# A change to a kernel

A Trainium2 kernel in Tile. Each change is traced through the code before it is run; then its result is given, and at the end why.

## The inputs

From the reference program:

~~~python
D_MODEL = 1024
BATCH = 1
SEQ = 1024
DEPTH = 1
N_NSA_HEADS = 8
NSA_KV_GROUPS = 2
NSA_HEAD_DIM = 64
CMP_LEN = 32
CMP_STRIDE = 16
CMP_HIDDEN = 256
SLC_BLOCK = 64
SLC_TOP_N = 16
WINDOW = 512
N_MLA_HEADS = 8
MLA_NOPE_DIM = 64
MLA_ROPE_DIM = 32
MLA_V_DIM = 64
MLA_Q_LORA = 256
MLA_KV_LORA = 128
ROPE_THETA = 10000.0
MIX_WIDTH = N_NSA_HEADS * NSA_HEAD_DIM + N_MLA_HEADS * MLA_V_DIM
D_FF = -(-8 * D_MODEL // (3 * 256)) * 256
D_PLE = 256
QBLK = 128
ALPHA = (2 * DEPTH) ** 0.25
BETA = (8 * DEPTH) ** -0.25
LN_EPS = 1e-5
RMS_EPS = 1e-6
NEG_INF = -1e30
FORCE_SCORE = 1e6
NSA_KV_W = NSA_KV_GROUPS * NSA_HEAD_DIM
IN_SPLITS = (N_NSA_HEADS * NSA_HEAD_DIM, NSA_KV_W, NSA_KV_W, NSA_KV_W, NSA_KV_W, NSA_KV_W, NSA_KV_W,
             3 * N_NSA_HEADS, MLA_Q_LORA, MLA_KV_LORA, MLA_ROPE_DIM)
D_IN = sum(IN_SPLITS)
kernel_name = 'hybrid_nsa_mla_deepnorm_block'
_first_inputs = setup_inputs
_narrow_inputs = setup_inputs
~~~

The reference program's inputs, by name, type and shape:

~~~text
x: float32 [1, 1024, 1024]
p: float32 [1, 1, 1024, 256]
w_in: float32 [1, 1024, 1720]
w_ck1: float32 [1, 2048, 256]
w_ck2: float32 [1, 256, 64]
pos_ck: float32 [1, 32, 64]
w_cv1: float32 [1, 2048, 256]
w_cv2: float32 [1, 256, 64]
pos_cv: float32 [1, 32, 64]
mla_q_norm: float32 [1, 256]
w_uq: float32 [1, 256, 768]
mla_kv_norm: float32 [1, 128]
w_ukv: float32 [1, 128, 1024]
w_out: float32 [1, 1024, 1024]
ln1_g: float32 [1, 1024]
ln1_b: float32 [1, 1024]
w_up: float32 [1, 1024, 5632]
w_down: float32 [1, 2816, 1024]
ln2_g: float32 [1, 1024]
ln2_b: float32 [1, 1024]
w_ple_gate: float32 [1, 1024, 1024]
w_ple: float32 [1, 256, 1024]
ln3_g: float32 [1, 1024]
ln3_b: float32 [1, 1024]
~~~

## The kernel

This version passes the check below. Parts that the changes do not touch are left out, as marked.

~~~python
import math
import numpy as np
import concourse.bass as bass
import concourse.tile as tile
from concourse import mybir
F32 = mybir.dt.float32
F32R = mybir.dt.float32r
AF = mybir.ActivationFunctionType
OP = mybir.AluOpType
PSUM = bass.MemoryType.PSUM
T = 1024
D = 1024
KT = D // 128
NB = T // 128
DH = 64
NCMP = 63
CSTEP = 16
HID = 256
WIN = 512
FF = 2816
NF = FF // 128
QL = 256
HM = 8
QKD = 96
ALPHA = 2.0 ** 0.25
LN_EPS = 1e-5
RMS_EPS = 1e-6
BIG = 1e33
LOWEST = 1e30
GELU_C = math.sqrt(2.0 / math.pi)
SLOTS = 43
HALVES = 8
PVLAG = 2
LAGS = (2, 2, 2)
SLOT = 64 + T
def f(ap):
    return ap.bitcast(F32)
def build(tc, A, out, dbg=None, stop=None):
    with tc.tile_pool(name="sb", bufs=1) as sb, tc.manual_schedule():
        body(tc, sb, A, out, dbg, stop)
def body(tc, sb, A, out, dbg, stop):
    nc = tc.nc
    pe, act, dve, pool = nc.tensor, nc.scalar, nc.vector, nc.gpsimd
    def dump(name, ap):
        if dbg is not None and name in dbg:
            nc.sync.dma_start(dbg[name], f(ap) if ap.dtype == F32R else ap)
    def slot(dt=F32, n=SLOT):
        return sb.tile([128, SLOT], dt, name="b", tag="b", bufs=SLOTS)[:, :n]
    def hslot(dt=F32, n=512):
        return sb.tile([128, 512], dt, name="h", tag="h", bufs=HALVES)[:, :n]
    def small(shape, tag, bufs, dt=F32):
        return sb.tile(shape, dt, name=tag, tag=tag, bufs=bufs)
    psum = {}
    def banks_of(n):
        if psum:
            psum["pool"].release()
            psum.clear()
        if n:
            psum["pool"] = tc.alloc_tile_pool(name="ps", bufs=1, space=PSUM, reuse_waits="tile")
            psum["n"] = n
    def bank():
        return psum["pool"].tile([128, 512], F32, name="p", tag="p", bufs=psum["n"])
    banks_of(8)
    def hi_lo(h, l, x, eng="act"):
        if eng == "act":
            act.activation(h, x, AF.Copy)
        else:
            pool.tensor_scalar(h, x, 1.0, 1.0, op0=OP.mult, op1=OP.mult)
        dve.tensor_sub(l, x, f(h))
    def mm3(ps, ah, al, bh, bl, start, stop):
        pe.matmul(ps, ah, bh, start=start, stop=False)
        pe.matmul(ps, ah, bl, start=False, stop=False)
        pe.matmul(ps, al, bh, start=False, stop=stop)
    def load_small(name, shape):
        t = sb.tile(shape, F32, name=name)
        nc.sync.dma_start(t, A[name])
        return t
    items = []
    for k in range(0, KT, 2):
        items += [(("x", k), A["xT"][k], T, "act"),
                  (("B", k), A["wB"][:, k:k + 2, :].rearrange("p k n -> p (k n)"), 768, "pool"),
                  (("x", k + 1), A["xT"][k + 1], T, "act")]
    for k in range(0, KT, 2):
        items.append((("A", k), A["wA"][:, k:k + 2, :].rearrange("p k n -> p (k n)"), 624, "pool"))
    def proj_item(ct):
        items.append((("T", ct), A["wT"][ct].rearrange("p k n -> p (k n)"), 1024, "pool"))
    for ct in (6, 7):
        proj_item(ct)
    for i, nm in enumerate(("k", "v")):
        for j in range(0, CSTEP, 4):
            items.append(((nm, j), A[f"wc{nm}1"][:, j:j + 4, :].rearrange("p j n -> p (j n)"), 1024, "pool"))
    proj_item(4)
    for nm in ("k", "v"):
        items.append(((nm, "2"), A[f"wc{nm}2"].rearrange("p k n -> p (k n)"), 256, "pool"))
    for ct in (5, 0, 1, 2, 3):
        proj_item(ct)
    for k in range(2):
        items.append((("uq", k), A["wuq"][:, k, :], 768, "pool"))
    items.append((("ukv", 0), A["wukv"], 1024, "pool"))
    for k in range(KT):
        items.append((("out", k), A["wout"][k], D, "pool"))
    for i in range(NF):
        items += [(("up", i, j), A["wup"][i, :, j, :], D, "pool") for j in range(2)]
        if i % 2 and i > 1:
            items[-1:-1] = [(("down", i - 3 + j), A["wdown"][i - 3 + j], D, "pool") for j in range(2)]
    items += [(("down", NF - 2 + j), A["wdown"][NF - 2 + j], D, "pool") for j in range(2)]
    for k in range(2):
        items.append((("p", k), A["pT"][k], T, "pool"))
        items.append((("ple", k), A["wple"][k], D, "pool"))
    for k in range(KT):
        items.append((("gate", k), A["wgate"][k], D, "pool"))
    where = {it[0]: i for i, it in enumerate(items)}
    assert len(where) == len(items)
    raw, parts = {}, {}
    at = {"dma": 0, "split": 0, "limit": where[("uq", 0)]}
    def fetch(to):
        while at["dma"] < min(to, at["limit"]):
            key, src, n, eng = items[at["dma"]]
            raw[key] = slot(n=n)
            step = n if key[0] != "x" else 512
            for c in range(0, n, step):
                nc.sync.dma_start(raw[key][:, c:c + step], src[:, c:c + step])
            at["dma"] += 1
    def split(to):
        fetch(to)
        while at["split"] < min(to, at["limit"]):
            key, src, n, eng = items[at["split"]]
            r = raw.pop(key)
            h, l = slot(F32R, n), slot(F32R, n)
            step = n if key[0] != "x" else 512
            for c in range(0, n, step):
                hi_lo(h[:, c:c + step], l[:, c:c + step], r[:, c:c + step], eng)
            parts[key] = (h, l)
            at["split"] += 1
    def get(key, ahead=1, dma=3):
        i = where[key] + 1
        split(i + ahead)
        fetch(i + dma)
        return parts.pop(key)
    fetch(6)
    ident = sb.tile([128, 128], F32, name="ident")
    half = sb.tile([128, 1], F32, name="half")
    gate = sb.tile([128, NB, 24], F32, name="gate")
    kpe = sb.tile([128, NB, 32], F32, name="kpe")
    rstd = sb.tile([128, 2, NB, 2], F32, name="rstd")
    dve.memset(half, -0.5)
    X = {}
    def natural(tag, n, evac, first):
        banks = [bank() for _ in range(NB)]
        for kk in range(0, KT, 2):
            if first:
                X[kk] = get(("x", kk), 3, 9)
                X[kk + 1] = get(("x", kk + 1), 3, 9)
            wh, wl = get((tag, kk))
            for k in (kk, kk + 1):
                c = slice((k - kk) * n, (k - kk + 1) * n)
                for tb in range(NB):
                    ts = slice(tb * 128, tb * 128 + 128)
                    mm3(banks[tb][:, :n], X[k][0][:, ts], X[k][1][:, ts], wh[:, c], wl[:, c],
                        k == 0, k == KT - 1)
                    if k == KT - 1:
                        evac(tb, banks[tb])
    lat = [slot(n=768).rearrange("p (t n) -> p t n", t=2) for _ in range(NB // 2)]
    def evac_b(tb, ps):
        t = lat[tb // 2][:, tb % 2, :]
        if tb % 2:
            act.activation(t, ps[:, :384], AF.Copy)
        else:
            dve.tensor_copy(t, ps[:, :384])
# ... lines 170 to 172 left out
    def rms():
        for tb in range(NB):
            sq = hslot(n=QL)
            t = lat[tb // 2][:, tb % 2, :]
            act.activation(sq, t[:, :QL], AF.Square, scale=1.0 / 16.0, accum_out=rstd[:, 0, tb, 0:1])
            act.activation(sq[:, :128], t[:, QL:], AF.Square, accum_out=rstd[:, 0, tb, 1:2])
        dve.tensor_scalar(rstd[:, 0, :, 0], rstd[:, 0, :, 0], 1.0, RMS_EPS, op0=OP.mult, op1=OP.add)
        dve.tensor_scalar(rstd[:, 0, :, 1], rstd[:, 0, :, 1], 1.0 / 128, RMS_EPS, op0=OP.mult, op1=OP.add)
        pool.tensor_tensor(rstd[:, 1, :, :], rstd[:, 0, :, :],
                           half.rearrange("p (a b) -> p a b", a=1).to_broadcast([128, NB, 2]), op=OP.pow)
    VV = [[slot(F32R, T).rearrange("p (t b a d) -> p t b a d", t=4, b=2, a=2) for _ in range(2)] for g in range(2)]
    kg = hslot().rearrange("p (t n) -> p t n", t=NB)
    def evac_a(tb, ps):
        v = ps[:, :256].rearrange("p (b g d) -> p b g d", b=2, g=2)
        V = [VV[g][tb // 4][:, tb % 4] for g in range(2)]
        for g in range(2):
            act.activation(V[g][:, :, 0, :], v[:, :, g, :], AF.Copy)
        act.activation(kg[:, tb, :56], ps[:, 256:312], AF.Copy)
        for g in range(2):
            dve.tensor_sub(V[g][:, :, 1, :], v[:, :, g, :], f(V[g][:, :, 0, :]))
    natural("A", 312, evac_a, False)
    def gates_rope():
        act.activation(gate, kg[:, :, 32:56], AF.Exp, scale=-1.0)
        t = hslot().rearrange("p (a t d) -> p a t d", a=2, t=NB)
        dve.tensor_mul(t[:, 0, :, :], kg[:, :, :32], cs[:, :, :32])
        dve.tensor_mul(t[:, 1, :, :16], kg[:, :, 16:32], cs[:, :, 32:48])
        dve.tensor_mul(t[:, 1, :, 16:], kg[:, :, :16], cs[:, :, 48:])
        dve.tensor_add(kpe, t[:, 0, :, :], t[:, 1, :, :])
        dve.tensor_scalar(gate, gate, 1.0, None, op0=OP.add)
        dve.reciprocal(gate, gate)
    QS = [None] * 8
    KS = [[None, None], [None, None]]
    KW = [[None, None], [None, None]]
    KC2 = [None, None]
    def evac_q(ct, hf, ps):
        ts = slice(hf * 512, hf * 512 + 512)
        for o in (0, 1):
            h = 2 * ct + o
            if hf == 0:
                QS[h] = slot(F32R, T)
            sc = -0.125 * 2.0 ** (h + 1)
            r = slice(64 * o, 64 * o + 64)
            r2 = slice(64 - 64 * o, 128 - 64 * o)
            act.activation(QS[h][r, ts], ps[r, :], AF.Copy, scale=sc)
            dve.scalar_tensor_tensor(QS[h][r2, ts], ps[r, :], sc, f(QS[h][r, ts]),
                                     op0=OP.mult, op1=OP.subtract)
    def evac_k(K, off):
        def go(ct, hf, ps):
            ts = slice(off + hf * 512, off + hf * 512 + 512)
            for g in (0, 1):
                if hf == 0:
                    K[g] = [slot(F32R, off + T), slot(F32R, off + T)]
                r = slice(64 * g, 64 * g + 64)
                r2 = slice(64 - 64 * g, 128 - 64 * g)
                h, l = K[g]
                act.activation(h[r, ts], ps[r, :], AF.Copy)
                dve.tensor_sub(l[r, ts], ps[r, :], f(h[r, ts]))
                act.activation(h[r2, ts], ps[r, :], AF.Copy)
                dve.tensor_sub(l[r2, ts], ps[r, :], f(h[r, ts]))
        return go
    def evac_c(i):
        def go(ct, hf, ps):
            if hf == 0:
                KC2[i] = slot(n=T).rearrange("p (g u) -> p g u", g=2)
            us = slice(hf * 256, hf * 256 + 256)
            for g in (0, 1):
                src = ps[64 * g:64 * g + 64, :].rearrange("p (u two) -> p two u", two=2)
                for par in (0, 1):
                    dst = KC2[i][64 * par:64 * par + 64, g, us]
                    if par:
                        dve.tensor_copy(dst, src[:, par, :])
                    else:
                        act.activation(dst, src[:, par, :], AF.Copy)
        return go
    def proj_t(ct, evac):
        wh, wl = get(("T", ct))
        for hf in range(2):
            ps = bank()
            ts = slice(hf * 512, hf * 512 + 512)
            for k in range(KT):
                c = slice(k * 128, k * 128 + 128)
                mm3(ps, wh[:, c], wl[:, c], X[k][0][:, ts], X[k][1][:, ts], k == 0, k == KT - 1)
            evac(ct, hf, ps)
    N2 = 2 * NCMP
    cpos = [load_small(n, [128, CSTEP]) for n in ("posk", "posv")]
    VC = sb.tile([64, 2, 2, DH], F32R, name="VC")
    blks = {}
    def comp_blk(i, j0):
        js = slice(j0, j0 + 4)
        blk, bh, bl = slot(n=4 * N2), slot(F32R, 4 * N2), slot(F32R, 4 * N2)
        b4 = blk.rearrange("p (j g c) -> p j g c", j=4, g=2)
        for g in range(2):
            base = KC2[i][:, g, :]
            src = bass.AP(tensor=base.tensor, offset=base.offset + j0,
                          ap=[base.ap[0], [1, 4], [8, NCMP]])
            dve.tensor_tensor(b4[:, :, g, :], src,
                              cpos[i][:, js].rearrange("p (j o) -> p j o", o=1).to_broadcast([128, 4, NCMP]),
                              op=OP.add)
        hi_lo(bh, bl, blk, "act")
        blks[i, j0] = bh, bl
    def comp_mm(i):
        ph = [bank(), bank()]
        for j0 in range(0, CSTEP, 4):
            if j0 + 4 < CSTEP:
                comp_blk(i, j0 + 4)
            elif i == 0:
                comp_blk(1, 0)
            wh, wl = get(("kv"[i], j0))
            bh, bl = blks.pop((i, j0))
            for j in range(4):
                bs = slice(j * N2, j * N2 + N2)
                for m in range(2):
                    ms = slice(j * HID + m * 128, j * HID + m * 128 + 128)
                    mm3(ph[m][:, :N2], wh[:, ms], wl[:, ms], bh[:, bs], bl[:, bs],
                        j0 + j == 0, j0 + j == CSTEP - 1)
        return ph
    def comp_act(ph):
        gl, hh, hl = slot(n=256), slot(F32R, 256), slot(F32R, 256)
        gl4 = gl.rearrange("p (m g c) -> p m g c", m=2, g=2)
        pool.memset(gl, 0.0)
        for m in range(2):
            u = hslot(n=4 * N2).rearrange("p (a n) -> p a n", a=4)
            p = ph[m][:, :N2]
            act.activation(u[:, 0, :], p, AF.Square)
            dve.tensor_scalar(u[:, 1, :], u[:, 0, :], 0.044715 * GELU_C, GELU_C, op0=OP.mult, op1=OP.add)
            dve.tensor_mul(u[:, 2, :], p, u[:, 1, :])
            act.activation(u[:, 3, :], u[:, 2, :], AF.Tanh)
            dve.tensor_scalar(u[:, 3, :], u[:, 3, :], 0.5, 0.5, op0=OP.mult, op1=OP.add)
            dve.tensor_mul(gl4[:, m, :, :NCMP], u[:, 3, :].rearrange("p (g c) -> p g c", g=2),
                           p.rearrange("p (g c) -> p g c", g=2))
        hi_lo(hh, hl, gl, "act")
        return hh, hl
    proj_t(6, evac_c(0))
    proj_t(7, evac_c(1))
    comp_blk(0, 0)
    phk = comp_mm(0)
    phv = comp_mm(1)
    hk = comp_act(phk)
    hv = comp_act(phv)
    proj_t(4, evac_k(KS, 64))
    (hh, hl), (w2h, w2l) = hk, get(("k", "2"))
    pk = bank()
    for m in range(2):
        s = slice(m * 128, m * 128 + 128)
        mm3(pk[:, :128], w2h[:, s], w2l[:, s], hh[:, s], hl[:, s], m == 0, m == 1)
    for g in range(2):
        act.activation(KS[g][0][:, :64], pk[:, g * 64:g * 64 + 64], AF.Copy)
        dve.tensor_sub(KS[g][1][:, :64], pk[:, g * 64:g * 64 + 64], f(KS[g][0][:, :64]))
    (hh, hl), (w2h, w2l) = hv, get(("v", "2"))
    pv = bank()
    for g in range(2):
        for m in range(2):
            a = slice(m * 128 + g * 64, m * 128 + g * 64 + 64)
            b = slice(m * 128, m * 128 + 64)
            mm3(pv[:64, g * 64:g * 64 + 64], hh[:, a], hl[:, a], w2h[:, b], w2l[:, b], m == 0, m == 1)
    for g in range(2):
        act.activation(VC[:, g, 0, :], pv[:64, g * 64:g * 64 + 64], AF.Copy)
        dve.tensor_sub(VC[:, g, 1, :], pv[:64, g * 64:g * 64 + 64], f(VC[:, g, 0, :]))
    proj_t(5, evac_k(KW, 0))
    gates_rope()
    rms()
    Ds = slot(n=T)
    nc.sync.dma_start(Ds, A["Ds"])
    Dw = slot(n=WIN + 128)
    nc.sync.dma_start(Dw, A["Dw"])
    Dc = load_small("Dc", [128, 120])
    for ct in range(4):
        proj_t(ct, evac_q)
    X.clear()
    banks_of(4)
    MX = {}
    def mix_tile(part, tb):
        if (part, tb // 2) not in MX:
            MX[part, tb // 2] = slot(n=T).rearrange("p (t k q) -> p t k q", t=2, k=4)
        return MX[part, tb // 2][:, tb % 2]
    def fused(W, ps, bias, scale, m):
        dve.tensor_tensor_reduce(out=W, in0=ps, in1=bias, op0=OP.add, op1=OP.min, scale=scale, scalar=LOWEST,
                                 accum_out=m)
    def qk_mm(ps, terms, c0, c1):
        for i, (q, k) in enumerate(terms):
            pe.matmul(ps, q, k[:, c0:c1], start=i == 0, stop=i == len(terms) - 1)
    def scores(W, n, terms, head, bias, scale, st, hbias=None):
        S = psum["pool"].tile([128, 2, 512], F32, name="s", tag="s", bufs=2)
        nch = 1 if head + n <= 512 else 2
        w = n // nch
        if head + w > 512:
            pc = bank()
            qk_mm(pc[:, :head], terms, 0, head)
            ph, off = pc[:, :head], 0
        else:
            ph, off = S[:, 0, :head], head
        for c in range(nch):
            if c == 0 and off:
                qk_mm(S[:, 0, :off + w], terms, 0, head + w)
            else:
                qk_mm(S[:, c, off:off + w], terms, head + c * w, head + c * w + w)
        if head:
            fused(W[:, :head], ph, hbias, scale, st[:, 0:1])
        m = st[:, 1:2] if head else st[:, 0:1]
        if nch == 1:
            fused(W[:, head:head + n], S[:, 0, off:off + w], bias, scale, m)
        else:
            fused(W[:, head:head + n].rearrange("p (c w) -> p c w", c=2), S[:, :, off:off + w],
                  bias.rearrange("p (c w) -> p c w", c=2), scale, m)
    class Unit:
        def __init__(self, n, segs, gates, guard, qk):
            self.n, self.segs, self.gates, self.guard, self._qk = n, segs, gates, guard, qk
        def qk(self):
            self.st = small([128, 6], "st", 24)
            self.W = slot(n=self.n)
            self._qk(self)
        def ex(self):
            k, st = len(self.segs), self.st
            for m, (c0, c1) in enumerate(self.segs):
                act.activation(self.W[:, c0:c1], self.W[:, c0:c1], AF.Exp, bias=st[:, m:m + 1], scale=-1.0,
                               accum_out=st[:, k + m:k + m + 1])
        def sm(self):
            k, st = len(self.segs), self.st
            if self.guard:
                dve.tensor_scalar(st[:, k:k + 1], st[:, k:k + 1], 1e-30, None, op0=OP.max)
            dve.reciprocal(st[:, 2 * k:3 * k], st[:, k:2 * k])
            for m, (c0, c1) in enumerate(self.segs):
                pool.tensor_scalar(self.W[:, c0:c1], self.W[:, c0:c1], st[:, 2 * k + m:2 * k + m + 1],
                                   self.gates[m], op0=OP.mult, op1=OP.mult)
    def nsa_unit(g, hh, qb, br):
        h = 4 * g + hh
        slope = 2.0 ** -(h + 1)
# ... lines 400 to 402 left out
        def qk(u):
            q = QS[h][:, qb * 128:qb * 128 + 128]
            if br == 0:
                scores(u.W, n - 64, [(q, KS[g][0]), (q, KS[g][1])], 64, Ds[:, T - 128 * (qb + 1):], slope, u.st,
                       Dc[:, 56 - 8 * qb:120 - 8 * qb])
            else:
                scores(u.W, n, [(q, KW[g][0][:, k0 * 128:]), (q, KW[g][1][:, k0 * 128:])], 0,
                       Dw[:, WIN + 128 - n:], slope, u.st)
# ... lines 411 to 414 left out
        def __init__(self, units, steps, first, fin):
            self.units, self.steps, self.first, self.fin = units, steps, first, fin
    state = {}
    held = []
    def tr(G, s):
        col, rows, u0, v = G.steps[s]
        pt = bank()
        th, tl = hslot(F32R), hslot(F32R)
        for i in range(u0, 4):
            pe.transpose(pt[:rows, i * 128:i * 128 + 128], G.units[i].W[:, col:col + rows], ident)
        c = slice(u0 * 128, 512)
        act.activation(th[:rows, c], pt[:rows, c], AF.Copy)
        dve.tensor_sub(tl[:rows, c], pt[:rows, c], f(th[:rows, c]))
        held.append((G, s, th, tl))
# ... lines 429 to 444 left out
    def slices(G, nsl):
        n = len(G.steps)
        def sl(a, b):
            def go():
                for s in range(a, b):
                    tr(G, s)
                    while len(held) > PVLAG:
                        pvm()
            return go
        cut = [round(i * n / nsl) for i in range(nsl + 1)]
        return [sl(a, b) for a, b in zip(cut[:-1], cut[1:])]
    def fold(ps):
        t = hslot()[:64, :]
        act.activation(t, ps[64:128, :], AF.Copy)
        return t
    def nsa_fin(g, qb):
        def go(ps):
            t = fold(ps)
            pv4 = ps[:64, :].rearrange("p (a b q) -> p b a q", a=2, b=2)
            t4 = t.rearrange("p (a b q) -> p b a q", a=2, b=2)
            M = mix_tile(0, qb)
            for o in range(2):
                dve.tensor_add(M[64 * o:64 * o + 64, 2 * g:2 * g + 2, :], pv4[:, o], t4[:, o])
        return go
    def mla_fin(h, q0):
        def go(ps):
            t = fold(ps)
            r = slice(64 * (h % 2), 64 * (h % 2) + 64)
            for i in range(0, 4, 2):
                mix_tile(1, q0 + i)
                c = slice(i * 128, i * 128 + 256)
                dve.tensor_add(MX[1, (q0 + i) // 2][r, :, h // 2, :],
                               ps[:64, c].rearrange("p (t q) -> p t q", t=2),
                               t[:, c].rearrange("p (t q) -> p t q", t=2))
        return go
    M = {}
    SC = QKD ** -0.5
    def lat_weights():
        at["limit"] = where[("ukv", 0)]
        M["wuq"] = [get(("uq", k), 0, 2 - k) for k in range(2)]
        M["gq"] = load_small("gq", [128, 2])
        M["gkv"] = load_small("gkv", [128, 1])
        M["cT"] = (slot(F32R, T), slot(F32R, T))
    def lat_a(tb):
        def go():
            t = lat[tb // 2][:, tb % 2, :]
            pool.tensor_scalar(t[:, :QL], t[:, :QL], rstd[:, 1, tb, 0:1], 1.0, op0=OP.mult, op1=OP.mult)
            pool.tensor_scalar(t[:, QL:], t[:, QL:], rstd[:, 1, tb, 1:2], 1.0, op0=OP.mult, op1=OP.mult)
        return go
    def lat_b(tb):
        def go():
            t = lat[tb // 2][:, tb % 2, :]
            ts = slice(tb * 128, tb * 128 + 128)
            pt = bank()
            for k in range(3):
                pe.transpose(pt[:, k * 128:k * 128 + 128], t[:, k * 128:k * 128 + 128], ident)
            qh, ql = [hslot(F32R, 256).rearrange("p (k n) -> p k n", k=2) for _ in range(2)]
            ch, cl = M["cT"]
            for (h, l, p, g) in ((qh[:, 0, :], ql[:, 0, :], pt[:, :128], M["gq"][:, 0:1]),
                                 (qh[:, 1, :], ql[:, 1, :], pt[:, 128:256], M["gq"][:, 1:2]),
                                 (ch[:, ts], cl[:, ts], pt[:, 256:384], M["gkv"][:, 0:1])):
                act.activation(h, p, AF.Copy, scale=g)
                dve.scalar_tensor_tensor(l, p, g, f(h), op0=OP.mult, op1=OP.subtract)
            M["qc", tb] = qh, ql
        return go
    def lat_c(tb):
        def go():
            qh, ql = M.pop(("qc", tb))
            c4 = cs[:, tb, :].rearrange("p (o d) -> p o d", o=1)
            for i in range(2):
                if tb % 2 == 0:
                    M["qn", i, tb // 2] = slot(n=768).rearrange("p (t h d) -> p t h d", t=2, h=4)
                qn = M["qn", i, tb // 2][:, tb % 2]
                pq = bank()
                for k in range(2):
                    wh, wl = M["wuq"][k]
                    c = slice(i * 384, i * 384 + 384)
                    mm3(pq[:, :384], qh[:, k, :], ql[:, k, :], wh[:, c], wl[:, c], k == 0, k == 1)
                act.activation(qn.rearrange("p h d -> p (h d)"), pq[:, :384], AF.Copy, scale=-SC)
                t = hslot(n=256).rearrange("p (a h d) -> p a h d", a=2, h=4)
                dve.tensor_mul(t[:, 0, :, :], qn[:, :, 64:], c4[:, :, :32].to_broadcast([128, 4, 32]))
                dve.tensor_mul(t[:, 1, :, :16], qn[:, :, 80:], c4[:, :, 32:48].to_broadcast([128, 4, 16]))
                dve.tensor_mul(t[:, 1, :, 16:], qn[:, :, 64:80], c4[:, :, 48:].to_broadcast([128, 4, 16]))
                dve.tensor_add(qn[:, :, 64:], t[:, 0, :, :], t[:, 1, :, :])
            if tb == NB - 1:
                M.pop("wuq")
                lat.clear()
# ... lines 532 to 536 left out
        for hf in range(2):
# ... lines 538 to 546 left out
    def lat_tri():
        M["tri"] = slot(n=T)
        nc.sync.dma_start(M["tri"], A["tri"])
    def lat_v(b, tb):
        def go():
            if tb % 2 == 0:
                M["v", b, tb // 2] = slot(F32R, T).rearrange("p (t h a d) -> p t h a d", t=2, h=4, a=2)
            V = M["v", b, tb // 2]
            ts = slice(tb * 128, tb * 128 + 128)
            c = slice(512 + b * 256, 768 + b * 256)
            (wh, wl), (ch, cl) = M["wkv"], M["cT"]
            p = bank()
            mm3(p[:, :256], ch[:, ts], cl[:, ts], wh[:, c], wl[:, c], True, True)
            p4 = p[:, :256].rearrange("p (h d) -> p h d", h=4)
            act.activation(V[:, tb % 2, :, 0, :], p4, AF.Copy)
            dve.tensor_sub(V[:, tb % 2, :, 1, :], p4, f(V[:, tb % 2, :, 0, :]))
        return go
    def lat_k(h):
        def go():
            (wh, wl), (ch, cl) = M["wkv"], M["cT"]
            c = slice(h * 64, h * 64 + 64)
            kh, kl = M["k"][h % 2]
            for hf in range(2):
                ts = slice(hf * 512, hf * 512 + 512)
                p = bank()
                mm3(p[:64, :], wh[:, c], wl[:, c], ch[:, ts], cl[:, ts], True, True)
                act.activation(kh[:64, ts], p[:64, :], AF.Copy)
                dve.tensor_sub(kl[:64, ts], p[:64, :], f(kh[:64, ts]))
        return go
    def lat_q(h):
        def go():
            M["q", h] = (slot(F32R, T), slot(F32R, T))
            qh, ql = M["q", h]
            for hf in range(2):
                p = bank()
                for i in range(4):
                    tb = 4 * hf + i
                    pe.transpose(p[:QKD, i * 128:i * 128 + 128],
                                 M["qn", h // 4, tb // 2][:, tb % 2, h % 4, :], ident)
                ts = slice(hf * 512, hf * 512 + 512)
                act.activation(qh[:QKD, ts], p[:QKD, :], AF.Copy)
                dve.tensor_sub(ql[:QKD, ts], p[:QKD, :], f(qh[:QKD, ts]))
        return go
    def mla_unit(h, qb):
        n = 128 * (qb + 1)
        def qk(u):
            (qh, ql), (kh, kl) = M["q", h], M["k"][h % 2]
            qs = slice(qb * 128, qb * 128 + 128)
            terms = [(qh[:QKD, qs], kh[:QKD, :]), (ql[:QKD, qs], kh[:QKD, :]), (qh[:QKD, qs], kl[:QKD, :])]
            scores(u.W, n, terms, 0, M["tri"][:, T - n:], 1.0, u.st)
        return Unit(n, [(0, n)], [1.0], False, qk)
    def pipeline(groups, hooks):
        pend = []
        t = 0
        prev = None
        for gi, G in enumerate(groups):
            for i, u in enumerate(G.units):
                u.qk()
                if prev is not None:
                    prev.sm()
                for hk in hooks.get((gi, i), []):
                    hk()
                while pend and pend[0][0] <= t:
                    pend.pop(0)[1]()
                u.ex()
                prev = u
                t += 1
            for k, s in enumerate(slices(G, 4)):
                pend.append((t + LAGS[gi // 16] + k, s))
        prev.sm()
        while pend:
            pend.pop(0)[1]()
        while held:
            pvm()
    groups = []
    for g in range(2):
        for qb in range(NB):
            for br in range(2):
                units = [nsa_unit(g, hh, qb, br) for hh in range(4)]
                def val(br, g, kb):
                    return lambda: VV[g][kb // 4][:, kb % 4, br, :, :].rearrange("p a d -> p (a d)")
                if br == 0:
                    steps = [(64 + 128 * kb, 128, 0, val(0, g, kb)) for kb in range(qb + 1)]
                    steps.append((0, 64, 0, lambda g=g: VC[:, g, :, :].rearrange("p a d -> p (a d)")))
                    groups.append(Group(units, steps, True, None))
                else:
                    k0 = max(0, qb - 4)
                    steps = [(128 * (kb - k0), 128, 0, val(1, g, kb)) for kb in range(k0, qb + 1)]
                    groups.append(Group(units, steps, False, nsa_fin(g, qb)))
    hooks = {}
    def hook(gi, i, fn):
        hooks.setdefault((gi, i), []).append(fn)
    def lv(h, kb):
        return lambda: M["v", h // 4, kb // 2][:, kb % 2, h % 4, :, :].rearrange("p a d -> p (a d)")
    NG = len(groups)
    hook(16, 0, lat_weights)
    for tb in range(NB):
        hook(17 + tb, 0, lat_a(tb))
        hook(17 + tb, 2, lat_b(tb))
        hook(18 + tb, 0, lat_c(tb))
    hook(27, 0, lat_pe)
    hook(29, 0, lat_k(0))
    hook(31, 1, lat_tri)
    hook(30, 0, lat_q(0))
    for tb in range(NB):
        hook(NG + tb // 4, tb % 4, lat_v(0, tb))
        hook(NG + 6 + tb // 4, tb % 4, lat_v(1, tb))
    for h in range(HM):
        if h:
            hook(NG + 2 * h - 1, 0, lat_k(h))
            hook(NG + 2 * h - 1, 2, lat_q(h))
        for q0 in (0, 4):
            steps = [(kb * 128, 128, max(0, kb - q0), lv(h, kb)) for kb in range(q0 + 4)]
            groups.append(Group([mla_unit(h, q0 + i) for i in range(4)], steps, True, mla_fin(h, q0)))
    if stop == 1:
        groups = groups[:NG]
    pipeline(groups, hooks)
    M.clear()
    banks_of(8)
    if stop == 1 or stop == 2:
        for part in range(stop):
            for tb in range(NB):
                dump(f"MX{part}{tb}", mix_tile(part, tb))
        banks_of(0)
        return
    def layer_norm(x, gb):
        g, b = gb
        s = small([128, 16], "ls", 4)
        for i in range(2):
            dve.bn_stats(s[:, 6 * i:6 * i + 6], x[:, i * 512:i * 512 + 512])
        dve.bn_aggr(s[:, 12:14], s[:, :12])
        dve.tensor_scalar(s[:, 14:15], s[:, 13:14], LN_EPS, None, op0=OP.add)
        pool.tensor_tensor(s[:, 15:16], s[:, 14:15], half, op=OP.pow)
        dve.tensor_scalar(x, x, s[:, 12:13], s[:, 15:16], op0=OP.subtract, op1=OP.mult)
        dve.tensor_mul(x, x, g)
        dve.tensor_add(x, x, b)
    def load_ln(i):
        r = []
        for n in (f"ln{i}_g", f"ln{i}_b"):
            t = slot(n=D)
            a = A[n]
            nc.sync.dma_start(t, bass.AP(tensor=a.tensor, offset=a.offset, ap=[[0, 128], [1, D]]))
            r.append(t)
        return r
    at["limit"] = len(items)
    ln = load_ln(1)
    WO = [get(("out", k), 0, 2) for k in range(KT)]
    acc = [None] * NB
    X1, XR, MH = {}, {}, {}
    def out_load(tb):
        XR[tb] = slot(n=D)
        nc.sync.dma_start(XR[tb], A["x"][tb * 128:tb * 128 + 128, :])
    def out_split(tb):
        mh, ml = slot(F32R, T), slot(F32R, T)
        for part in range(2):
            c = slice(part * 512, part * 512 + 512)
            hi_lo(mh[:, c], ml[:, c], mix_tile(part, tb).rearrange("p k q -> p (k q)"))
        MH[tb] = mh, ml
    def out_proj(tb):
        mh, ml = MH.pop(tb)
        xr = XR.pop(tb)
        acc[tb] = slot(n=D)
        for c in range(2):
            p = bank()
            cs_ = slice(c * 512, c * 512 + 512)
            for k in range(KT):
                ks = slice(k * 128, k * 128 + 128)
                mm3(p, mh[:, ks], ml[:, ks], WO[k][0][:, cs_], WO[k][1][:, cs_], k == 0, k == KT - 1)
            dve.scalar_tensor_tensor(acc[tb][:, cs_], xr[:, cs_], ALPHA, p, op0=OP.mult, op1=OP.add)
        layer_norm(acc[tb], ln)
    def tr_x1(tb):
        hf, q = tb // 4, tb % 4
        if q == 0:
            for kp in range(4):
                X1[hf, kp] = [slot(F32R, T).rearrange("p (k t) -> p k t", k=2) for _ in range(2)]
        for b in range(2):
            p = bank()
            for i in range(4):
                k = 4 * b + i
                pe.transpose(p[:, i * 128:i * 128 + 128], acc[tb][:, k * 128:k * 128 + 128], ident)
            for j in range(2):
                h, l = [a[:, :, q * 128:q * 128 + 128] for a in X1[hf, 2 * b + j]]
                src = p[:, j * 256:j * 256 + 256].rearrange("p (k t) -> p k t", k=2)
                act.activation(h, src, AF.Copy)
                dve.tensor_sub(l, src, f(h))
    out_load(0)
    out_load(1)
    out_split(0)
    for tb in range(NB):
        if tb + 2 < NB:
            out_load(tb + 2)
        if tb + 1 < NB:
            out_split(tb + 1)
        out_proj(tb)
        if 2 <= tb < 6:
            tr_x1(tb - 2)
    WO = None
    if stop == 3:
        for tb in range(NB):
            dump(f"X1{tb}", acc[tb])
        banks_of(0)
        return
    H = {}
    def ffn_up(i, between=None):
        hh, hl = slot(F32R, T), slot(F32R, T)
        p = {}
        m = {}
        w = [None, None]
        order = [(0, 0), (0, 1), (1, 0), (1, 1)] if between is None else [(0, 0), (1, 0), (0, 1), (1, 1)]
        for n, (j, hf) in enumerate(order):
            if w[j] is None:
                w[j] = get(("up", i, j))
            p[j, hf] = bank()
            for k in range(KT):
                xh, xl = [a[:, k % 2, :] for a in X1[hf, k // 2]]
                c = slice(k * 128, k * 128 + 128)
                mm3(p[j, hf], w[j][0][:, c], w[j][1][:, c], xh, xl, k == 0, k == KT - 1)
            ts = slice(hf * 512, hf * 512 + 512)
            if j == 0:
                m[hf] = hslot()
                act.activation(m[hf], p[j, hf], AF.Silu)
            else:
                dve.tensor_mul(m[hf], m[hf], p[j, hf])
                hi_lo(hh[:, ts], hl[:, ts], m[hf], "act")
            if between is not None and n < 2:
                between(n)
        H[i] = (hh, hl)
    def ffn_down(fs, after):
        wd = {i: get(("down", i)) for i in fs}
        for tb in range(NB):
            ts = slice(tb * 128, tb * 128 + 128)
            for c in range(2):
                cs_ = slice(c * 512, c * 512 + 512)
                p = bank()
                for i in fs:
                    (hh, hl), (dh, dl) = H[i], wd[i]
                    mm3(p, hh[:, ts], hl[:, ts], dh[:, cs_], dl[:, cs_], i == fs[0], i == fs[-1])
                if fs[0] == 0:
                    dve.scalar_tensor_tensor(acc[tb][:, cs_], acc[tb][:, cs_], ALPHA, p, op0=OP.mult, op1=OP.add)
                else:
                    dve.tensor_add(acc[tb][:, cs_], acc[tb][:, cs_], p)
            if after is not None:
                after(tb)
        for i in fs:
            H.pop(i)
    tr_x1(4)
    tr_x1(5)
    ffn_up(0, lambda n: tr_x1(6 + n))
    ffn_up(1)
    for i in range(2, NF, 2):
        ffn_up(i)
        ffn_down([i - 2, i - 1], None)
        ffn_up(i + 1)
    X1.clear()
    ln2, ln3 = load_ln(2), load_ln(3)
    X2 = {}
    def after2(tb):
        layer_norm(acc[tb], ln2)
    def tr_x2(tb):
        h, l = slot(F32R, T), slot(F32R, T)
        for b in range(2):
            p = bank()
            for i in range(4):
                k = 4 * b + i
                pe.transpose(p[:, i * 128:i * 128 + 128], acc[tb][:, k * 128:k * 128 + 128], ident)
            c = slice(b * 512, b * 512 + 512)
            act.activation(h[:, c], p, AF.Copy)
            dve.tensor_sub(l[:, c], p, f(h[:, c]))
        X2[tb] = (h, l)
    def ple(tb):
        ts = slice(tb * 128, tb * 128 + 128)
        xh, xl = X2.pop(tb)
        for c in range(2):
            cs_ = slice(c * 512, c * 512 + 512)
            g = bank()
            for k in range(KT):
                ks = slice(k * 128, k * 128 + 128)
                mm3(g, xh[:, ks], xl[:, ks], WG[k][0][:, cs_], WG[k][1][:, cs_], k == 0, k == KT - 1)
            p = bank()
            for k in range(2):
                mm3(p, PT[k][0][:, ts], PT[k][1][:, ts], WP[k][0][:, cs_], WP[k][1][:, cs_], k == 0, k == 1)
            m = hslot()
            act.activation(m, g, AF.Sigmoid)
            dve.tensor_mul(m, m, p)
            dve.scalar_tensor_tensor(acc[tb][:, cs_], acc[tb][:, cs_], ALPHA, m, op0=OP.mult, op1=OP.add)
        layer_norm(acc[tb], ln3)
        nc.sync.dma_start(out[tb * 128:tb * 128 + 128, :], acc[tb])
    ffn_down([NF - 2, NF - 1], after2)
    PT, WP = [None] * 2, [None] * 2
    for k in range(2):
        PT[k] = get(("p", k))
        WP[k] = get(("ple", k))
    WG = [get(("gate", k)) for k in range(KT)]
    tr_x2(0)
    tr_x2(1)
    for tb in range(NB):
        ple(tb)
        if tb + 2 < NB:
            tr_x2(tb + 2)
    banks_of(0)
def consts():
    o = {"ident": np.eye(128, dtype=np.float32)}
    inv = (np.float32(10000.0) ** (-np.arange(16, dtype=np.float32) / np.float32(16))).astype(np.float32)
    ang = (np.arange(T, dtype=np.float32)[:, None] * inv[None, :]).astype(np.float64)
    co, si = np.cos(ang).astype(np.float32), np.sin(ang).astype(np.float32)
    cs = np.concatenate([co, co, -si, si], -1)
    o["cs"] = np.ascontiguousarray(cs.reshape(NB, 128, 64).transpose(1, 0, 2))
    i = np.arange(128)[:, None]
    d = i + 896 - np.arange(T)[None, :]
    o["Ds"] = np.where(d >= 0, d, BIG).astype(np.float32)
    d = i + WIN - np.arange(WIN + 128)[None, :]
    o["Dw"] = np.where((d >= 0) & (d < WIN), d, BIG).astype(np.float32)
    d = i + 896 - np.arange(T)[None, :]
    o["tri"] = np.where(d >= 0, 0.0, BIG).astype(np.float32)
    d = i + 896 - 31 - 16 * np.arange(120)[None, :]
    o["Dc"] = np.where(d >= 0, d, BIG).astype(np.float32)
    return o
def layouts(I):
# ... lines 865 to 867 left out
    o["x"] = c(x)
    o["xT"] = c(x.T.reshape(KT, 128, T))
    wk = w.reshape(KT, 128, -1)
    off = [0, 512, 640, 768, 896, 1024, 1152, 1280, 1304, 1560, 1688, 1720]
    q, kc, vc, ks, vs, kw, vw, gl, cq, ckv, kpe = [wk[:, :, a:b] for a, b in zip(off[:-1], off[1:])]
    o["wT"] = c(np.stack([q[:, :, i * 128:i * 128 + 128] for i in range(4)] + [ks, kw, kc, vc]).transpose(0, 2, 1, 3))
    o["wA"] = c(np.concatenate([vs, vw, kpe, gl], -1).transpose(1, 0, 2))
    o["wB"] = c(np.concatenate([cq, ckv], -1).transpose(1, 0, 2))
    for n, m in (("posk", "pos_ck"), ("posv", "pos_cv")):
        o[n] = c(I[m][0].reshape(CSTEP, 128).T)
    for n, m in (("wck1", "w_ck1"), ("wcv1", "w_cv1")):
        o[n] = c(I[m][0].reshape(CSTEP, 128, HID).transpose(1, 0, 2))
    for n, m in (("wck2", "w_ck2"), ("wcv2", "w_cv2")):
        a = I[m][0].reshape(2, 128, DH).transpose(1, 0, 2)
        o[n] = c(np.concatenate([a, a], -1))
    o["wuq"] = c(I["w_uq"][0].reshape(2, 128, HM * QKD).transpose(1, 0, 2))
    a = I["w_ukv"][0].reshape(128, HM, 2, 64)
    o["wukv"] = c(a.transpose(0, 2, 1, 3).reshape(128, 1024))
    o["gq"] = c(I["mla_q_norm"][0].reshape(2, 128).T)
    o["gkv"] = c(I["mla_kv_norm"][0].reshape(128, 1))
    o["wout"] = c(I["w_out"][0].reshape(KT, 128, D))
    a = I["w_up"][0].reshape(KT, 128, 2, NF, 128)
    o["wup"] = c(a.transpose(3, 1, 2, 0, 4).reshape(NF, 128, 2, KT * 128))
    o["wdown"] = c(I["w_down"][0].reshape(NF, 128, D))
    o["wgate"] = c(I["w_ple_gate"][0].reshape(KT, 128, D))
    o["wple"] = c(I["w_ple"][0].reshape(2, 128, D))
    o["pT"] = c(I["p"][0, 0].T.reshape(2, 128, T))
    for n in ("ln1_g", "ln1_b", "ln2_g", "ln2_b", "ln3_g", "ln3_b"):
        o[n] = c(I[n])
    o.update(consts())
    return o
def kernel(**inputs):
    import concourse.bacc as bacc
    from concourse.bass_utils import run_bass_kernel_spmd
    arrays = layouts({k: np.asarray(v) for k, v in inputs.items()})
    nc = bacc.Bacc("TRN2", target_bir_lowering=False, num_devices=1)
    A = {n: nc.dram_tensor("in_" + n, a.shape, mybir.dt.from_np(a.dtype), kind="ExternalInput").ap()
         for n, a in arrays.items()}
    out = nc.dram_tensor("out", (T, D), F32, kind="ExternalOutput").ap()
    with tile.TileContext(nc) as tc:
        build(tc, A, out)
    r = run_bass_kernel_spmd(nc, [{"in_" + n: a for n, a in arrays.items()}], core_ids=[0])
    return r.results[0]["out"].reshape(1, T, D)
~~~

## The check

Each version is built for the chip and then run in the instruction-level simulator with its race detector on. The run must end, and the outputs must be finite and agree with the reference within bounds. A version can fail by a data race, a semaphore race, a deadlock, NaN or inf, wrong values, a read of memory that it has not written, or a refusal by the build. The simulator fills memory that was never written with NaN and refuses most reads of bytes that still belong to an earlier tile. Tile gives a tile its slot at its first write; tiles of one tag take their slots in the order in which the code first writes them, while other ready work may be reordered; a deadlock over slots is found when the kernel is built.

## Change 1, to the kernel above

~~~diff
--- before.py
+++ after.py
@@ -31,6 +31,8 @@
 SLOTS = 43
 HALVES = 8
 PVLAG = 2
+LASTF = 4
+OUTW = (0, 0, 0, 0, 1, 2, 3, 4)
 LAGS = (2, 2, 2)
 SLOT = 64 + T
 def f(ap):
@@ -61,12 +63,15 @@
     def bank():
         return psum["pool"].tile([128, 512], F32, name="p", tag="p", bufs=psum["n"])
     banks_of(8)
-    def hi_lo(h, l, x, eng="act"):
-        if eng == "act":
+    def hi_lo(h, l, x, eng="ad"):
+        if eng[0] == "a":
             act.activation(h, x, AF.Copy)
         else:
             pool.tensor_scalar(h, x, 1.0, 1.0, op0=OP.mult, op1=OP.mult)
-        dve.tensor_sub(l, x, f(h))
+        if eng[1] == "d":
+            dve.tensor_sub(l, x, f(h))
+        else:
+            pool.tensor_tensor(l, x, f(h), op=OP.subtract)
     def mm3(ps, ah, al, bh, bl, start, stop):
         pe.matmul(ps, ah, bh, start=start, stop=False)
         pe.matmul(ps, ah, bl, start=False, stop=False)
@@ -77,38 +82,45 @@
         return t
     items = []
     for k in range(0, KT, 2):
-        items += [(("x", k), A["xT"][k], T, "act"),
-                  (("B", k), A["wB"][:, k:k + 2, :].rearrange("p k n -> p (k n)"), 768, "pool"),
-                  (("x", k + 1), A["xT"][k + 1], T, "act")]
+        items += [(("x", k), A["xT"][k], T, "ad"),
+                  (("B", k), A["wB"][:, k:k + 2, :].rearrange("p k n -> p (k n)"), 768, "pd"),
+                  (("x", k + 1), A["xT"][k + 1], T, "ad")]
     for k in range(0, KT, 2):
-        items.append((("A", k), A["wA"][:, k:k + 2, :].rearrange("p k n -> p (k n)"), 624, "pool"))
+        items.append((("A", k), A["wA"][:, k:k + 2, :].rearrange("p k n -> p (k n)"), 624, "pd"))
     def proj_item(ct):
-        items.append((("T", ct), A["wT"][ct].rearrange("p k n -> p (k n)"), 1024, "pool"))
+        items.append((("T", ct), A["wT"][ct].rearrange("p k n -> p (k n)"), 1024, "pd"))
     for ct in (6, 7):
         proj_item(ct)
     for i, nm in enumerate(("k", "v")):
         for j in range(0, CSTEP, 4):
-            items.append(((nm, j), A[f"wc{nm}1"][:, j:j + 4, :].rearrange("p j n -> p (j n)"), 1024, "pool"))
+            items.append(((nm, j), A[f"wc{nm}1"][:, j:j + 4, :].rearrange("p j n -> p (j n)"), 1024, "pd"))
     proj_item(4)
+    proj_item(5)
     for nm in ("k", "v"):
-        items.append(((nm, "2"), A[f"wc{nm}2"].rearrange("p k n -> p (k n)"), 256, "pool"))
-    for ct in (5, 0, 1, 2, 3):
+        items.append(((nm, "2"), A[f"wc{nm}2"].rearrange("p k n -> p (k n)"), 256, "pd"))
+    for ct in range(4):
         proj_item(ct)
     for k in range(2):
-        items.append((("uq", k), A["wuq"][:, k, :], 768, "pool"))
-    items.append((("ukv", 0), A["wukv"], 1024, "pool"))
+        items.append((("uq", k), A["wuq"][:, k, :], 768, "pd"))
+    items.append((("ukv", 0), A["wukv"], 1024, "pd"))
     for k in range(KT):
-        items.append((("out", k), A["wout"][k], D, "pool"))
-    for i in range(NF):
-        items += [(("up", i, j), A["wup"][i, :, j, :], D, "pool") for j in range(2)]
-        if i % 2 and i > 1:
-            items[-1:-1] = [(("down", i - 3 + j), A["wdown"][i - 3 + j], D, "pool") for j in range(2)]
-    items += [(("down", NF - 2 + j), A["wdown"][NF - 2 + j], D, "pool") for j in range(2)]
+        items.append((("out", k), A["wout"][k], D, "pp"))
+    chunks = [[i, i + 1] for i in range(0, NF - LASTF, 2)] + [list(range(NF - LASTF, NF))]
+    plan = [("up", 0), ("up", 1)]
+    for fs in chunks[:-1]:
+        i = sum(p[0] == "up" for p in plan)
+        plan += [("up", i), ("down", fs), ("up", i + 1)]
+    plan += [("up", i) for i in range(sum(p[0] == "up" for p in plan), NF)]
+    for what, i in plan + [("down", chunks[-1])]:
+        if what == "up":
+            items += [(("up", i, j), A["wup"][i, :, j, :], D, "pd") for j in range(2)]
+        else:
+            items += [(("down", n), A["wdown"][n], D, "pd") for n in i]
     for k in range(2):
-        items.append((("p", k), A["pT"][k], T, "pool"))
-        items.append((("ple", k), A["wple"][k], D, "pool"))
+        items.append((("p", k), A["pT"][k], T, "ad"))
+        items.append((("ple", k), A["wple"][k], D, "ap"))
     for k in range(KT):
-        items.append((("gate", k), A["wgate"][k], D, "pool"))
+        items.append((("gate", k), A["wgate"][k], D, "ap" if k % 2 else "ad"))
     where = {it[0]: i for i, it in enumerate(items)}
     assert len(where) == len(items)
     raw, parts = {}, {}
@@ -268,7 +280,7 @@
             dve.tensor_tensor(b4[:, :, g, :], src,
                               cpos[i][:, js].rearrange("p (j o) -> p j o", o=1).to_broadcast([128, 4, NCMP]),
                               op=OP.add)
-        hi_lo(bh, bl, blk, "act")
+        hi_lo(bh, bl, blk, "ad")
         blks[i, j0] = bh, bl
     def comp_mm(i):
         ph = [bank(), bank()]
@@ -300,7 +312,7 @@
             dve.tensor_scalar(u[:, 3, :], u[:, 3, :], 0.5, 0.5, op0=OP.mult, op1=OP.add)
             dve.tensor_mul(gl4[:, m, :, :NCMP], u[:, 3, :].rearrange("p (g c) -> p g c", g=2),
                            p.rearrange("p (g c) -> p g c", g=2))
-        hi_lo(hh, hl, gl, "act")
+        hi_lo(hh, hl, gl, "ad")
         return hh, hl
     proj_t(6, evac_c(0))
     proj_t(7, evac_c(1))
@@ -310,6 +322,7 @@
     hk = comp_act(phk)
     hv = comp_act(phv)
     proj_t(4, evac_k(KS, 64))
+    proj_t(5, evac_k(KW, 0))
     (hh, hl), (w2h, w2l) = hk, get(("k", "2"))
     pk = bank()
     for m in range(2):
@@ -328,17 +341,16 @@
     for g in range(2):
         act.activation(VC[:, g, 0, :], pv[:64, g * 64:g * 64 + 64], AF.Copy)
         dve.tensor_sub(VC[:, g, 1, :], pv[:64, g * 64:g * 64 + 64], f(VC[:, g, 0, :]))
-    proj_t(5, evac_k(KW, 0))
     gates_rope()
     rms()
+    for ct in range(4):
+        proj_t(ct, evac_q)
+    X.clear()
     Ds = slot(n=T)
     nc.sync.dma_start(Ds, A["Ds"])
     Dw = slot(n=WIN + 128)
     nc.sync.dma_start(Dw, A["Dw"])
     Dc = load_small("Dc", [128, 120])
-    for ct in range(4):
-        proj_t(ct, evac_q)
-    X.clear()
     banks_of(4)
     MX = {}
     def mix_tile(part, tb):
@@ -658,6 +670,13 @@
         for q0 in (0, 4):
             steps = [(kb * 128, 128, max(0, kb - q0), lv(h, kb)) for kb in range(q0 + 4)]
             groups.append(Group([mla_unit(h, q0 + i) for i in range(4)], steps, True, mla_fin(h, q0)))
+    def out_w(n):
+        def go():
+            at["limit"] = len(items)
+            split(where[("out", 0)] + n)
+        return go
+    for i, n in enumerate(OUTW):
+        hook(NG + 14 + i // 4, i % 4, out_w(n))
     if stop == 1:
         groups = groups[:NG]
     pipeline(groups, hooks)
@@ -671,15 +690,16 @@
         return
     def layer_norm(x, gb):
         g, b = gb
-        s = small([128, 16], "ls", 4)
+        s = small([128, 18], "ls", 4)
         for i in range(2):
             dve.bn_stats(s[:, 6 * i:6 * i + 6], x[:, i * 512:i * 512 + 512])
         dve.bn_aggr(s[:, 12:14], s[:, :12])
         dve.tensor_scalar(s[:, 14:15], s[:, 13:14], LN_EPS, None, op0=OP.add)
         pool.tensor_tensor(s[:, 15:16], s[:, 14:15], half, op=OP.pow)
-        dve.tensor_scalar(x, x, s[:, 12:13], s[:, 15:16], op0=OP.subtract, op1=OP.mult)
+        dve.tensor_scalar(s[:, 16:17], s[:, 12:13], -1.0, s[:, 15:16], op0=OP.mult, op1=OP.mult)
+        act.activation(x, x, AF.Identity, scale=s[:, 15:16], bias=s[:, 16:17])
         dve.tensor_mul(x, x, g)
-        dve.tensor_add(x, x, b)
+        pool.tensor_tensor(x, x, b, op=OP.add)
     def load_ln(i):
         r = []
         for n in (f"ln{i}_g", f"ln{i}_b"):
@@ -755,7 +775,7 @@
         order = [(0, 0), (0, 1), (1, 0), (1, 1)] if between is None else [(0, 0), (1, 0), (0, 1), (1, 1)]
         for n, (j, hf) in enumerate(order):
             if w[j] is None:
-                w[j] = get(("up", i, j))
+                w[j] = get(("up", i, j), 2 if j else 1)
             p[j, hf] = bank()
             for k in range(KT):
                 xh, xl = [a[:, k % 2, :] for a in X1[hf, k // 2]]
@@ -767,13 +787,12 @@
                 act.activation(m[hf], p[j, hf], AF.Silu)
             else:
                 dve.tensor_mul(m[hf], m[hf], p[j, hf])
-                hi_lo(hh[:, ts], hl[:, ts], m[hf], "act")
+                hi_lo(hh[:, ts], hl[:, ts], m[hf], "ad")
             if between is not None and n < 2:
                 between(n)
         H[i] = (hh, hl)
-    def ffn_down(fs, after):
-        wd = {i: get(("down", i)) for i in fs}
-        for tb in range(NB):
+    def ffn_down(fs, tbs, wd):
+        for tb in tbs:
             ts = slice(tb * 128, tb * 128 + 128)
             for c in range(2):
                 cs_ = slice(c * 512, c * 512 + 512)
@@ -785,23 +804,18 @@
                     dve.scalar_tensor_tensor(acc[tb][:, cs_], acc[tb][:, cs_], ALPHA, p, op0=OP.mult, op1=OP.add)
                 else:
                     dve.tensor_add(acc[tb][:, cs_], acc[tb][:, cs_], p)
-            if after is not None:
-                after(tb)
-        for i in fs:
-            H.pop(i)
     tr_x1(4)
     tr_x1(5)
-    ffn_up(0, lambda n: tr_x1(6 + n))
-    ffn_up(1)
-    for i in range(2, NF, 2):
-        ffn_up(i)
-        ffn_down([i - 2, i - 1], None)
-        ffn_up(i + 1)
+    for what, i in plan:
+        if what == "up":
+            ffn_up(i, (lambda n: tr_x1(6 + n)) if i == 0 else None)
+        else:
+            ffn_down(i, range(NB), {n: get(("down", n)) for n in i})
+            for n in i:
+                H.pop(n)
     X1.clear()
     ln2, ln3 = load_ln(2), load_ln(3)
     X2 = {}
-    def after2(tb):
-        layer_norm(acc[tb], ln2)
     def tr_x2(tb):
         h, l = slot(F32R, T), slot(F32R, T)
         for b in range(2):
@@ -831,18 +845,28 @@
             dve.scalar_tensor_tensor(acc[tb][:, cs_], acc[tb][:, cs_], ALPHA, m, op0=OP.mult, op1=OP.add)
         layer_norm(acc[tb], ln3)
         nc.sync.dma_start(out[tb * 128:tb * 128 + 128, :], acc[tb])
-    ffn_down([NF - 2, NF - 1], after2)
-    PT, WP = [None] * 2, [None] * 2
-    for k in range(2):
-        PT[k] = get(("p", k))
-        WP[k] = get(("ple", k))
-    WG = [get(("gate", k)) for k in range(KT)]
-    tr_x2(0)
-    tr_x2(1)
+    fs = chunks[-1]
+    wd = {n: get(("down", n)) for n in fs}
+    tail = where[("p", 0)]
+    PT, WP, WG = [None] * 2, [None] * 2, [None] * KT
     for tb in range(NB):
+        ffn_down(fs, [tb], wd)
+        split(tail + 3 * (tb + 1))
+        layer_norm(acc[tb], ln2)
+        if tb >= 2:
+            tr_x2(tb - 2)
+        if tb == 3:
+            for k in range(2):
+                PT[k], WP[k] = get(("p", k)), get(("ple", k))
+            for k in range(KT):
+                WG[k] = get(("gate", k))
+        if tb >= 4:
+            ple(tb - 4)
+    tr_x2(6)
+    ple(4)
+    tr_x2(7)
+    for tb in range(5, NB):
         ple(tb)
-        if tb + 2 < NB:
-            tr_x2(tb + 2)
     banks_of(0)
 def consts():
     o = {"ident": np.eye(128, dtype=np.float32)}
~~~

### Trace

1. The hunks in order.
 - Constants `LASTF = 4` and `OUTW` are added.
 - `hi_lo` takes a two-letter engine code, and the low half may go to `pool.tensor_tensor`.
 - `items` is recoded: `("T",5)` moves before `("k","2")`, the out weights become "pp", `chunks`/`plan` order the up and down weights, and the tail weights become "ad"/"ap".
 - `comp_blk` and `comp_act` use the new codes.
 - `proj_t(5, ...)` moves before the second compression matmul.
 - Ds, Dw and Dc load after the q projections.
 - `out_w` hooks are added in groups NG+14 and NG+15 (tag "b").
 - `layer_norm` gains two columns, an ACT Identity and a Pool add.
 - `ffn_up` takes ahead 2 for j=1, and `ffn_down` takes `tbs` and `wd`.
 - The tail interleaves the last `ffn_down`, `split(tail + 3 * (tb + 1))`, `layer_norm`, `tr_x2` and `ple`. It touches tags "b", "h", "p" and "ls".

2. `hi_lo`. With "pp" or "ap" the line `pool.tensor_tensor(l, x, f(h), op=OP.subtract)` reads x and h and writes l, all SBUF slots. Pool never meets PSUM here, because those codes occur only on DMA-loaded items. The unseen lines of `lat_pe` may call `hi_lo`; they are not guessed at.

3. `layer_norm`. Column 16 is written by DVE as mean × -1 × rstd, after Pool wrote column 15. ACT then computes x·rstd − mean·rstd, which equals the old (x − mean)·rstd up to rounding. The tile is `[128, 18]`, so columns 12 to 16 fit. The "ls" growth is 8 bytes by 4 buffers, up to 128 bytes if padded to 32. Does that overrun SBUF? 43 × 4352 = 187136, 8 × 2048 = 16384, and the visible small tiles, padded, come to about 5.3 KB. That is near 208.8 KB (decimal), or about 210.9 KB if cs is a 2 KiB tile of its own. The Trainium skill's SBUF page gives about 208 KiB usable, which is 212992 bytes. It fits by what is printed.

4. Front section, slots of tag "b". X holds 16, lat 4, VV 4, KS 4, hk and hv 4: 32. At `proj_t(5)`, T5 takes 2 and KW 4, the split of ("k","2") takes 2, and raws v2 and T0 take 2: 42. At ct=3 of the q projections: 16+4+4+4+4, plus T3 2, plus QS 8 = 42. The earlier order had Ds and Dw on top, giving 44 against 43. That still ran, because QS[7] is written on ACT while PE can finish the hf=1 matmuls and free X without it. So an excess in code order is fatal only if the freeing work itself depends on the blocked write. The moved loads reduce the pressure.

5. `out_w`. NG = 32, so the hooks land in groups 46 and 47. Trips with n=0 split nothing new past ("out",0). The last trip, n=4, has out weights 0 to 3 split, 8 slots. Live beside them are MX 8, tri 1, k 2, q 2, v 4 and about 10 W tiles: 27, plus 8 and a raw is 36. The later `get(("out", k), 0, 2)` finds the parts already present. No shortage.

6. FFN plan. `chunks` is [0,1] to [16,17], then [18,19,20,21]. `plan` runs up0, up1, then up2, down[0,1], up3, and so on to up18, down[16,17], up19, up20, up21. All 22 ups occur, and item order equals use order. Middle trip, up(i,1) before a down: acc 8, X1 16, H 6, two up weights 4, two down weights 4, one raw: 39. Last trip, up21: 24 + H 8 + 4 + 4 + 1 = 41. Both are under 43.

7. Tail, before its loop. X1 is dead after up21. Live: acc 8, H for 18 to 21 is `hh, hl = slot(F32R, T), slot(F32R, T)` four times, so 8; `wd = {n: get(("down", n)) for n in fs}` is 4 × 2 = 8; ln2 and ln3 are 4. Base: 28. The get of ("down",21) also splits ("p",0) and fetches two raws.

8. Tail loop, `split(tail + 3 * (tb + 1))`. The tail items are p0, ple0, p1, ple1, gate0 to gate7: twelve, two slots each.
 - tb=0: items up to 3 are split, 28+6 = 34.
 - tb=1: up to 6, 28+12 = 40 (raws transient, at most 41).
 - tb=2: up to 9 asks for 28+18 = 46, above 43, and `tr_x2(0)` then asks for 2 more.
 - tb=3: up to 12 asks for 52.

9. Does anything release a slot between tb=1 and tb=3? p, ple and gate parts are first read in `ple(0)` at tb=4. H and `wd` are read by `ffn_down(fs, [tb], wd)` for every tb up to 7. ln2 is read by `layer_norm(acc[tb], ln2)` up to tb=7, and ln3 from `ple(0)` on. acc lives to the end. Only raws come free, and each one feeds a split that takes two. So no slot beyond 43 appears until `ffn_down` of tb=7, or `ple`, has run.

10. Could the excess be harmless, as in step 4? There PE could go on without the blocked write. Here the gate splits are `act.activation(h, x, AF.Copy)` followed by a DVE or Pool subtract. ACT stops at the gate that finds no slot, and the following DVE subtracts wait on it. The whole body stands in `tc.manual_schedule()`, where every engine issues its instructions in the order in which the code writes them, so the later `dve.tensor_add(acc[tb]...)` of `ffn_down` sits behind them. From tb=3 to tb=7 `ffn_down` needs 10 banks of 8, each emptied by those DVE adds.

11. Could reordering lift `ffn_down` 5 to 7 ahead? Its banks carry tag "p", whose tiles are first written in code order. `ple(0)` at tb=4 writes its "p" tiles earlier in the code, and its first matmul reads X2(0). X2(0) is a tag "b" tile written after gate2 to gate4, which lack slots. So `ple(0)` cannot start its banks, `ffn_down` of tb=5 cannot take its own, and H and `wd` never come free. The cycle is closed: gate slots wait on `ffn_down(7)`, which waits on `ple(0)`, which needs all eight gates (`for k in range(KT)`).

12. Check of the count. Does a smaller base avoid it? `ple(0)` alone needs PT, WP and WG 24, X2 2, acc 8 and ln3 2 = 36. The still pending `ffn_down` of tb 5 to 7 needs H 8, `wd` 8 and ln2 2: 54 together. No error of one or two slots closes an excess of 11. The earlier tail had no such overlap, since `ffn_down` ended before the gates were fetched (24+8+2+4 = 38).

13. Weighing. The front move, `out_w`, the Pool subtract and the new `layer_norm` show no fault. The tail demands 54 slots where `SLOTS = 43`, on every schedule, with the releases behind the demand. The forecast is a deadlock over tag "b" slots, expected to be found when the kernel is built.

Verdict before the run: it deadlocks (chance of passing: 4 in 100).

### Result

The version deadlocked.

~~~text
DeadlockException: Deadlock detected!
Tile b_12291 (needed by I-12293, InstActivation from kernel.py::68) is waiting for a slot of tag 'b' (without tag= or offset=, a tile's tag is its name) of pool 'sb' (bufs=43); all of that tag's slots are held by b_11491, b_11492, b_11751, b_11752, b_11879, b_11880, b_12003, b_12004, b_12061, b_12062, b_12065, b_12066, b_12127, b_12129, b_12131, b_12133, b_12137, b_12138, b_12143, b_12144, b_12149, b_12150, b_12183, b_12184, b_12187, b_12188, b_12235, b_12236, b_12239, b_12240, b_12243, b_12244, b_12285, b_12287, b_12289, b_7419, b_7490, b_7561, b_7658, b_7747, b_7836, b_7923, b_7986.
If the tiles on a line above must be live at the same time, raise bufs= for their tag or give some of them another tag.
  line 931, in kernel: with tile.TileContext(nc) as tc:
~~~

## Trying a fix

Steps 8 to 11 found it. The 43 holders fit step 7's base of 28, twelve halves of six split tail items and raws b_12285, b_12287, b_12289; b_12291 is gate2's high half. Splits must stop at `("gate", 0)`, and `ple` must follow the last `ffn_down`.

~~~diff
--- before.py
+++ after.py
@@ -852,20 +852,16 @@
     for tb in range(NB):
         ffn_down(fs, [tb], wd)
-        split(tail + 3 * (tb + 1))
+        split(min(tail + 3 * (tb + 1), where[("gate", 0)]))
         layer_norm(acc[tb], ln2)
-        if tb >= 2:
+        if 2 <= tb < 4:
             tr_x2(tb - 2)
-        if tb == 3:
-            for k in range(2):
-                PT[k], WP[k] = get(("p", k)), get(("ple", k))
-            for k in range(KT):
-                WG[k] = get(("gate", k))
-        if tb >= 4:
-            ple(tb - 4)
-    tr_x2(6)
-    ple(4)
-    tr_x2(7)
-    for tb in range(5, NB):
+    for k in range(2):
+        PT[k], WP[k] = get(("p", k)), get(("ple", k))
+    for k in range(KT):
+        WG[k] = get(("gate", k))
+    for tb in range(NB):
         ple(tb)
+        if tb + 2 < NB:
+            tr_x2(tb + 2)
     banks_of(0)
 def consts():
~~~

In the loop the base of 28, four split items at 8 and two X2 pairs at 4 make 40. After it H, `wd` and ln2 are free: acc 8, ln3 2, X2 4 and at most 25 for tail halves and raws make 39. Both stay under 43. No new tile or tag is added. What remains is that values and races were never reached: the Pool subtract, the Identity form of `layer_norm` and the moved loads. They look sound by steps 2 to 5. Chance of passing: 88 in 100.

The patched version passed the check.

The run confirms that the patched tail builds, ends and gives right values; it was not run on a chip. The patch cures the fault. It gives up the overlap of `ple`, of later `tr_x2` calls and of the gate splits with the last `ffn_down`. "Splits must stop at `("gate", 0)`" is too strict: with `("gate", 0)` split as well, the base of 28, five split items at 10 and two X2 pairs at 4 make 42. The kept hunks passed only together, so none is proven alone.

## Why change 1 failed

The deciding rule comes with the check: a tile takes its slot at its first write, and tiles of one tag are first written in code order. A demand above `SLOTS` is therefore fatal when each release that could meet it waits on work behind the blocked write. Before change 1, `ffn_down([NF - 2, NF - 1], after2)` stood ahead of the gets of the gates, so no release of its operands waited on a split of the gates.

On a chip. The build stops while the instructions are being ordered, so no program exists and nothing reaches a chip.

The trace in hindsight. The forecast was right, and steps 8 to 11 decided it: the stop came at tb=2, as step 8 implies. Step 5's closing remark holds only for out weights 0 to 3: the hooks stop at `n = 4`, and out weights 4 to 7 are split by the later `get`. Step 4's account of how the 44-slot order had still run is an inference about the builder. Steps 2, 3 and 5 lean on left-out lines, such as those of `lat_pe` and the tile for cs. The first result settles that reordering did not bring `ffn_down` 5 to 7 ahead, but it stops before the values and races of steps 2 and 3 could be tested. The patched version keeps the Pool subtract, the `out_w` hooks, the moved loads and the new `layer_norm`, and it passed, which agrees with steps 2 to 5. No second fault appeared.

To carry over. When a change starts prefetching later weights inside a loop whose own operands stay live to its last trip, add up the tag's live tiles trip by trip, raws included. Where the sum exceeds the slots, check that some release can come without the blocked write: it must not wait on that write in any way, such as through data, through an engine's queue or through the order in which the tiles of any tag, the same one included, are first written. A release that stands later in the code is harmless if it does not wait on that write in any such way.
